# A change to a kernel

A Trainium2 kernel in raw Bass. Each change is traced through the code before it is run; then its result is given, and at the end why.

## The inputs

From the reference program:

~~~python
D_MODEL = 1024
BATCH = 1
SEQ = 1024
DEPTH = 2
N_MIXERS = 2
N_CONV_LAYERS = (DEPTH + N_MIXERS - 1) // N_MIXERS
N_MLA_LAYERS = DEPTH // N_MIXERS
CONV_WIDTH = 3
N_HEADS = 8
Q_LORA_RANK = 384
KV_LORA_RANK = 256
QK_NOPE_DIM = 128
QK_ROPE_DIM = 64
QK_HEAD_DIM = QK_NOPE_DIM + QK_ROPE_DIM
V_HEAD_DIM = 128
LATENT_DIM = Q_LORA_RANK + KV_LORA_RANK + QK_ROPE_DIM
ROPE_THETA = 10000.0
Q_BLOCK = 128
N_GROUPS = 8
EXPERTS_PER_GROUP = 8
N_EXPERTS = N_GROUPS * EXPERTS_PER_GROUP
TOP_K = 2
D_FF_EXPERT = 384
MOE_BLOCK = 128
RMS_EPS = 1e-6
MAX_POS_OFFSET = 1024
kernel_name = 'hybrid_conv_mla_hier_moe_encoder'
_drawn_inputs = setup_inputs
def setup_inputs(seed: int = 0) -> dict:
    key = jax.random.key(seed)
    ks = iter(jax.random.split(key, 32))
    f32 = jnp.float32
    def w(shape, fan_in):
        return jax.random.normal(next(ks), shape, f32) * (fan_in ** -0.5)
    def gain(shape):
        return 1.0 + 0.02 * jax.random.normal(next(ks), shape, f32)
    x = jax.random.normal(next(ks), (BATCH, SEQ, D_MODEL), f32)
    offsets = jax.random.randint(next(ks), (BATCH, 1), 0, MAX_POS_OFFSET, dtype=jnp.int32)
    positions = offsets + jnp.arange(SEQ, dtype=jnp.int32)[None, :]
    nc, nm, L = N_CONV_LAYERS, N_MLA_LAYERS, DEPTH
    return {
        'x': x,
        'positions': positions,
        'conv_norm_w': gain((nc, D_MODEL)),
        'conv_w_in': w((nc, D_MODEL, 3 * D_MODEL), D_MODEL),
        'conv_k': w((nc, CONV_WIDTH, D_MODEL), CONV_WIDTH),
        'conv_w_out': w((nc, D_MODEL, D_MODEL), D_MODEL),
        'mla_norm_w': gain((nm, D_MODEL)),
        'mla_w_down': w((nm, D_MODEL, LATENT_DIM), D_MODEL),
        'mla_q_lat_norm': gain((nm, Q_LORA_RANK)),
        'mla_kv_lat_norm': gain((nm, KV_LORA_RANK)),
        'mla_w_q_up': w((nm, Q_LORA_RANK, N_HEADS * QK_HEAD_DIM), Q_LORA_RANK),
        'mla_w_kv_up': w((nm, KV_LORA_RANK, N_HEADS * (QK_NOPE_DIM + V_HEAD_DIM)), KV_LORA_RANK),
        'mla_q_head_norm': gain((nm, QK_HEAD_DIM)),
        'mla_k_head_norm': gain((nm, QK_HEAD_DIM)),
        'mla_w_out': w((nm, N_HEADS * V_HEAD_DIM, D_MODEL), N_HEADS * V_HEAD_DIM),
        'ffn_norm_w': gain((L, D_MODEL)),
        'router_w_group': w((L, D_MODEL, N_GROUPS), D_MODEL),
        'router_b_group': 0.01 * jax.random.normal(next(ks), (L, N_GROUPS), f32),
        'router_w_expert': w((L, D_MODEL, N_EXPERTS), D_MODEL),
        'router_b_expert': 0.01 * jax.random.normal(next(ks), (L, N_EXPERTS), f32),
        'exp_w_gate': w((L, N_EXPERTS, D_MODEL, D_FF_EXPERT), D_MODEL),
        'exp_w_up': w((L, N_EXPERTS, D_MODEL, D_FF_EXPERT), D_MODEL),
        'exp_w_down': w((L, N_EXPERTS, D_FF_EXPERT, D_MODEL), D_FF_EXPERT),
    }
def setup_inputs(seed=0):
    import zlib
    import numpy as np
    out = dict(_drawn_inputs(seed))
    spreads = {}
    factors = {'mla_norm_w': 8.0,
     'mla_q_lat_norm': 8.0,
     'mla_kv_lat_norm': 8.0,
     'mla_q_head_norm': 8.0,
     'mla_k_head_norm': 8.0,
     'router_b_group': 5.728,
     'router_b_expert': 4.174}
    for name, (base, spread) in spreads.items():
        noise = np.random.default_rng([zlib.crc32(name.encode()), seed]).standard_normal(out[name].shape)
        drawn = base * np.exp(spread * noise) if base else spread * noise
        out[name] = __import__('jax').numpy.asarray(drawn.astype(out[name].dtype))
    for name, factor in factors.items():
        out[name] = (out[name] * factor).astype(out[name].dtype)
    return out
~~~

## The kernel

This version passes the check below. Parts that the changes do not touch are left out, as marked.

~~~python
from contextlib import ExitStack
import numpy as np
import concourse.bass as bass
from concourse import mybir
F32 = mybir.dt.float32
I32 = mybir.dt.int32
BF16 = mybir.dt.bfloat16
F32R = mybir.dt.float32r
ALU = mybir.AluOpType
ACT = mybir.ActivationFunctionType
X = mybir.AxisListType.X
P = 128
D, S = 1024, 1024
# ... lines 14 to 49 left out
class Core:
    def __init__(self, nc, ins, out, ctx):
# ... lines 52 to 66 left out
        self.before = sb("before", [P, P], BF16)
        self.ones = sb("ones", [P, P], BF16)
# ... lines 69 to 89 left out
        self.arena = sb("arena", [P, self.arena_words])
# ... lines 91 to 94 left out
        self.both = self.typed("both", at + piece.at[0], [P, NT, NE], BF16)
# ... lines 96 to 109 left out
        self.ps = ctx.enter_context(nc.psum_tensor("ps", [P, 8, BANK], F32))
        self.h_rows = nc.dram_tensor("h_rows", [S, D], F32, kind="Internal").ap()
        self.y_rows = nc.dram_tensor("y_rows", [2 * S, D], F32, kind="Internal").ap()
    def typed(self, name, at, shape, dt, place=None):
        place = self.arena_at if place is None else place
        t = self.nc.alloc_sbuf_tensor_at(name, shape, dt, offset=place + 4 * at)
        return t[tuple(slice(None) for _ in shape)]
# ... lines 117 to 139 left out
class Sems:
    def __init__(self, nc, tag):
        self.nc, self.tag, self.all = nc, tag, []
    def __call__(self, name):
        s = self.nc.alloc_semaphore(f"{self.tag}_{name}")
# ... lines 145 to 149 left out
class Norm:
    def __init__(self, c, sems, which, route, banks, logit_bank=None, split=None):
# ... lines 152 to 154 left out
        def sems(name):
            return named(f"{name}_{which}")
# ... lines 157 to 194 left out
        act.activation(row, xt, ACT.Copy, scale=c.rstd[:, t:t + 1]).then_inc(self.rows_ready, 1)
# ... lines 196 to 272 left out
    def dve_route(self, dve, t):
# ... lines 274 to 319 left out
        tt(c.both[:, ts, :], c.chosen[:, 0, ts, :], c.chosen[:, 1, ts, :], ALU.add, False)
# ... lines 321 to 327 left out
        for u in (t, t + 1):
            tt(c.earlier[:, u + 1, :], c.earlier[:, u, :], c.both[:, u, :], ALU.add)
        assert step.n == self.ROUTE_STEPS, step.n
    ROUTE_STEPS = 35
class ExpertWeights:
    SPARE_AT = 23568
    def __init__(self, c, layer):
# ... lines 335 to 339 left out
        self.gate_up = [self.piece(2, KD * FF) for _ in range(2)]
        for i in range(2):
            self.gate_up.append(c.typed(f"gate_up{layer}_{i}", i * words, [P, 2, KD * FF], F32, c.hT_at))
# ... lines 343 to 501 left out
def conv_phase(c, experts, places):
# ... lines 503 to 554 left out
    with nc.Block() as block:
        @block.sync
        def _(sp):
# ... lines 558 to 597 left out
        def _(pool):
            step = Chain(pool, consts)
            step.mark(pool.memset(c.ident[:, :], 0.0))
            step.mark(pool.memset(c.ones[:, :], 1.0))
            step.mark(pool.memset(ones_f, 1.0))
            step.mark(pool.memset(c.before[:, :], 1.0))
# ... lines 604 to 616 left out
            step.mark(pool.affine_select(out=c.before[:, :], in_=c.before[:, :], compare_op=ALU.is_gt, fill=0.0,
# ... lines 618 to 646 left out
        def _(act):
# ... lines 648 to 700 left out
        def _(dve):
# ... lines 702 to 762 left out
        def _(pe):
# ... lines 764 to 865 left out
def moe_phase(c, layer, experts, places=None):
# ... lines 867 to 940 left out
    with nc.Block() as block:
        @block.sync
        def _(sp):
# ... lines 944 to 963 left out
        def _(pool):
# ... lines 965 to 1016 left out
        def _(act):
# ... lines 1018 to 1061 left out
        def _(dve):
# ... lines 1063 to 1174 left out
                with dve.Fori(0, NE // 2 - 1) as pair:
                    e = pair * 2
                    for slot in range(2):
                        expert_x(g0 + e + slot + 1, 1 - slot)
                        expert_h(g0 + e + slot, slot)
                expert_x(g0 + NE - 1, 1)
                expert_h(g0 + NE - 2, 0)
                expert_h(g0 + NE - 1, 1)
            if not last:
                make_gates(step)
                places.dve_low(dve)
        @block.tensor
        def _(pe):
            for s in (x_turned, gate_up_products, h_turned):
                pe.sem_inc(s, AHEAD)
            pe.sem_inc(y_products, DOWN_AHEAD)
            tok = c.ps[:, 0, :]
            pe.matmul(tok, c.before[:, :], c.both[:, :, :].rearrange("p t e -> p (t e)"), start=True, stop=False)
            pe.matmul(tok, c.ones[:, :], earlier[:, 0:NT, :].rearrange("p t e -> p (t e)"),
                      start=False, stop=True).then_inc(counted, 1)
            pe.matmul(c.ps[:, 1, 0:NE], c.ones[:, :], earlier[:, NT, :], start=True, stop=True).then_inc(counted, 1)
            def index_products(r):
                for n in range(2 * NT):
                    if n % NT == 0:
                        pe.wait_ge(onehot_ready, 2 * r + n // NT + 1)
                    for part in range(2):
                        last_ = pe.matmul(c.ps[:, IDX_BANK, FF:FF + NE], onehot[:, n, :],
                                          coded[:, n // NT, n % NT, part, :], start=(n + part == 0),
                                          stop=(n == 2 * NT - 1 and part == 1))
                last_.then_inc(idx_products, 1)
            def spread_gates(r):
                pe.wait_ge(gates_coded, r + 1)
                for n in range(2 * NT):
                    for part in range(GATE_PARTS):
                        last_ = pe.matmul(c.ps[:, IDX_BANK, FF + NE:FF + 2 * NE], onehot[:, n, :],
                                          gate_coded[:, n // NT, n % NT, part, :], start=(n + part == 0),
                                          stop=(n == 2 * NT - 1 and part == GATE_PARTS - 1))
                last_.then_inc(gate_products, 1)
            index_products(0)
            count = rounds(pe)
            pe.wait_ge(cleared, 1)
            def turn_x(g, slot):
                pe.wait_ge(gather_done[slot], g * 8 + (16 - 8 * slot))
                pe.wait_ge(xT_ready, g + free(0))
                rows = gathered[:, slot, :].rearrange("p (m j) -> p j m", j=4)
                for j in range(4):
                    last_ = pe.transpose(c.ps[:, slot, j * P:(j + 1) * P], rows[:, j, :], c.ident[:, :])
                last_.then_inc(x_turned, 1)
            def gate_and_up(g, slot, w_slot):
                pe.wait_ge(xT_ready, g + done(0))
                pe.wait_ge(w_gate_up_loaded[w_slot], g * 8 + (32 - 8 * w_slot))
                pe.wait_ge(gate_up_copied, g + free(0))
                for half in range(2):
                    for j in range(4):
                        for i, row in enumerate((0, RANKS)):
                            last_ = pe.matmul(c.ps[row:row + RANKS, 2 + slot, 0:FF], xT[:, slot, j, half, :],
                                              w_gate_up[w_slot][:, i, (4 * half + j) * FF:(4 * half + j + 1) * FF],
                                              start=(half + j == 0), stop=(half == 1 and j == 3))
                last_.then_inc(gate_up_products, 1)
            def turn_h(g, slot):
                pe.wait_ge(gate_up_copied, g + done(0))
                pe.wait_ge(hidden_ready, g + free(0))
                rows = gate_up[:, slot, :].rearrange("p (m j) -> p j m", j=KF)
                for j in range(KF):
                    last_ = pe.transpose(c.ps[:, 4 + slot, j * P:(j + 1) * P], rows[:, j, :], c.ident[:, :])
                last_.then_inc(h_turned, 1)
            def down(g, slot, w_slot):
                pe.wait_ge(hidden_ready, g + done(0))
                pe.wait_ge(w_down_loaded[w_slot], g * 4 + (16 - 4 * w_slot))
                pe.wait_ge(y_copied, g + free(0))
                for j in range(KF):
                    for half in range(2):
                        last_ = pe.matmul(c.ps[half * RANKS:(half + 1) * RANKS, 6 + slot, :], hidden[:, slot, j, :],
                                          w_down[w_slot][:, j, half * BANK:(half + 1) * BANK],
                                          start=(j == 0), stop=(j == KF - 1))
                last_.then_inc(y_products, 1)
            with pe.Fori(0, count) as r:
                g0 = r * NE
                def expert(g, n):
                    gate_and_up(g, n % 2, n % GU_SLOTS)
# ... lines 1255 to 1260 stand in the diff
                pe.wait_ge(gate_up_copied, g0 + free(1))
                if last:
                    spread_gates(r)
                index_products(r + 1)
                turn_h(g0, 0)
                with pe.Fori(0, NE // GU_SLOTS - 1) as turn:
                    for n in range(1, GU_SLOTS + 1):
                        expert(g0 + turn * GU_SLOTS + n, n)
                for e in range(NE - GU_SLOTS + 1, NE - 1):
                    expert(g0 + e, e)
                if last:
                    down(g0 + NE - 2, 0, DOWN_SLOTS - 2)
                    gate_and_up(g0 + NE - 1, 1, GU_SLOTS - 1)
                else:
                    gate_and_up(g0 + NE - 1, 1, GU_SLOTS - 1)
                    down(g0 + NE - 2, 0, DOWN_SLOTS - 2)
                turn_h(g0 + NE - 1, 1)
                down(g0 + NE - 1, 1, DOWN_SLOTS - 1)
    sems.all += experts.sems.all
    sems.clear()
def attention_phase(c, experts, places):
    nc, ins = c.nc, c.ins
    sems = Sems(nc, "mla")
    piece = c.carve(c.whole_arena)
    latT = piece(KQ + KKV, S)
    w_q = piece(2, KQ, QD)
    w_kv = piece(2, KKV, NOPE + VD)
    heads_at = (KQ + KKV) * S + 2 * (KQ * QD + KKV * (NOPE + VD))
    K_SETS = 3
    k_split = c.typed("k_split", heads_at, [P, 2, K_SETS, S], F32R)
    q_split = c.typed("q_split", heads_at + 2 * K_SETS * S, [P, 2, 2, S], F32R)
    v_at = heads_at + (2 * K_SETS + 4) * S
    V_RING = 3 * NT
    v_split = c.typed("v_split", v_at, [P, V_RING, 2, VD], F32R)
    V_FIRST = 12
    raw_early = c.whole_arena[:, v_at + 20 * 2 * VD:v_at + 20 * 2 * VD + 2 * (QD + NOPE + VD)].rearrange(
        "p (i m) -> p i m", i=2)
    assert places.RING_AT + 2 * D == v_at + V_FIRST * 2 * VD
    assert v_at + 20 * 2 * VD + 2 * (QD + NOPE + VD) <= places.EARLY_AT
    probsT = c.typed("probsT", v_at + 2 * V_RING * VD, [P, 2, NT, 2 * P], F32R)
    piece = c.carve(c.whole_arena[:, v_at + 2 * V_RING * VD + 4 * NT * P:])
    piece_t, rope_gain = places.piece_t, places.rope_gain
    lat_gain, qk_gain = places.lat_gain, places.qk_gain
    rows_words = c.rows[:, :, :].rearrange("p a d -> p (a d)")
    rows_early = rows_words.rearrange("p (i j m) -> p i j m", i=NT, j=4)
    piece_r = c.carve(rows_words[:, 2 * D:])
    k_rope = piece_t(NT, ROPE)
    cos_q = piece_t(NT, ROPE)
    sin_q = piece_t(NT, ROPE)
    q_k_rows = piece_r(2, 4, P)
    raw = piece_r(2, QD + NOPE + VD)
    junk = (piece_t(QD + NOPE), c.logits[:, :, :].rearrange("p t n -> p (t n)")[:, 0:QD + NOPE])
    rot = piece(4, ROPE)
    head_sumsq = piece_t(2, 2)
    head_sum2 = piece_t(2, 2)
    head_var = piece_t(2, 2)
    head_rstd = piece_t(2, 2)
    k_rope_sumsq = piece_t(NT, 2)
    row_max = piece_t(2, 2)
    minus_max = piece_t(2, 1)
    row_sum = piece_t(2, 1)
    row_rec = piece_t(2, 1)
    lat_sumsq = piece_t(NT, 2)
    lat_var = piece_t(NT, 3)
    lat_rstd = piece_t(NT, 3)
    eps_var = piece_t(NT, 1)
    early_piece = c.carve(c.whole_arena[:, places.EARLY_AT:])
    lat_rows = early_piece(2, QL + KVL)
    k_raw = early_piece(NT, ROPE)
    pos_f = early_piece(NT)
    inv_freq = early_piece(ROPE // 2)
    angle = early_piece(NT, ROPE // 2)
    turns_ = early_piece(NT, ROPE // 2)
    sine = early_piece(NT, ROPE // 2)
    cosine = early_piece(NT, ROPE // 2)
    k_tmp = early_piece(NT, ROPE)
    k_tmp2 = early_piece(NT, ROPE)
    hT_split, w_lat_high, w_lat_low = places.hT_split, places.w_high, places.w_low
    w_out = c.arena[:, 0:KD * D].rearrange("p (h k d) -> p h k d", h=2, k=KD)
    w_out_high = c.typed("mla_w_out_high", KD * D, [P, 2, KD, BANK], F32R)
# ... lines 1341 to 1422 left out
    with nc.Block() as block:
        @block.sync
        def _(sp):
# ... lines 1426 to 1447 left out
        def _(pool):
# ... lines 1449 to 1489 left out
        def _(act):
# ... lines 1491 to 1607 left out
        def _(dve):
# ... lines 1609 to 1817 left out
        def _(pe):
# ... lines 1819 to 1983 left out
~~~

## The check

Each version is built for the chip and then run in the instruction-level simulator with its race detector on. The run must end, and the outputs must be finite and agree with the reference within bounds. A version can fail by a data race, a semaphore race, a deadlock, NaN or inf, wrong values, a read of memory that it has not written, or a refusal by the build. The simulator fills memory that was never written with NaN and refuses most reads of bytes that still belong to an earlier tile.

## Change 1, to the kernel above

~~~diff
--- before.py
+++ after.py
@@ -1255,6 +1255,8 @@
                     turn_x(g + 1, (n + 1) % 2)
                     down(g - 1, (n - 1) % 2, (n - 1) % DOWN_SLOTS)
                     turn_h(g, n % 2)
+                for _ in range(48):
+                    pe.matmul(c.ps[:, 4, 0:P], c.before[:, :], c.ones[:, :], start=True, stop=True)
                 turn_x(g0, 0)
                 gate_and_up(g0, 0, 0)
                 turn_x(g0 + 1, 1)
~~~

### Trace

1. The diff has one hunk, in `moe_phase`, PE stream, inside `with pe.Fori(0, count) as r:`, after `def expert` and before `turn_x(g0, 0)`. It adds 48 matmuls with stationary `c.before` and moving `c.ones`, writing `c.ps[:, 4, 0:P]` (bank 4, bytes 0 to 511 of 2048, all four quadrants), each `start=True, stop=True`. No semaphore is waited on or incremented, and no existing line moves.

2. Operands. `before` and `ones` are both `[P, P], BF16`, in tensors of their own outside the arena. K is 128, M is 128, N is 128, and the output is fp32 of 512 bytes within one bank. The same pair serves already in `pe.matmul(tok, c.before...)` and `pe.matmul(tok, c.ones...)`. They are written by Pool in the conv block (`memset`, then `affine_select`), before this block begins. Values are 0 or 1, so the products are finite counts up to 128. No printed line of this block writes either tensor.

3. Who uses bank 4? `turn_h(g, slot)` writes `4 + slot`, so bank 4 holds even experts, columns 0 to 383. `turn_x` uses banks 0 and 1, `gate_and_up` 2 and 3, `down` 6 and 7. The last reader of bank 4 for an expert fills `hidden[:, slot]` and its progress is `hidden_ready`; its lines are left out.

4. Round 0. Earlier PE writes in the block are bank 0, bank 1 and `IDX_BANK`. No `turn_h` has run, so the transposed-hidden reader has nothing in bank 4: it needs `h_turned` from `turn_h(g0, 0)`, which follows the fillers on PE. Conv readers belong to an earlier block.

5. Round 1, g0 = NE = 64. The last bank 4 write in round 0 is `turn_h(62, 0)`, in `expert(g0 + e, e)` for e = 62, the last value of `range(NE - GU_SLOTS + 1, NE - 1)`. Could its reader still be at work? `down(g0 + NE - 2, 0, ...)` first executes `pe.wait_ge(hidden_ready, g + done(0))` with g = 62, in both the `last` and the other branch. It needs `hidden[:, 0]` complete, which is bank 4's evacuation. Afterwards `turn_h(63, 1)` writes bank 5 only, and `down(63, 1, ...)` waits for that too. Thus bank 4 is drained before the next round's fillers. A middle or last round has the same offsets in g0.

6. Could the fillers damage a later group? Their `start=True` clears the has_written bits of bank 4. The next writer is `turn_h(g0, 0)`, whose transposes restart the data; the fillers leave no open group there. Matmuls start and complete in program order, by the Trainium skill's PSUM page, so a filler cannot land on top of the transposes. The bank's reads come behind `h_turned`, incremented on the last transpose, after all fillers.

7. Is `IDX_BANK` equal to 4? That would matter: `index_products(0)` runs just before the loop and its DVE-side reader is not awaited before the fillers; the collision rule is per bank and quadrant, so columns 384 to 447 would not help. The constant is in left-out lines. The columns `FF:FF + NE` and `FF + NE:FF + 2 * NE` fit the tail of banks 2 to 5. The guard before `index_products(r + 1)` is `pe.wait_ge(gate_up_copied, g0 + free(1))`, the wait `gate_and_up(g0 + 1, 1)` would need for bank 3. For bank 4 or 5 that wait would add nothing, since step 5 shows those banks drained at the round's end. The printed wait therefore indicates bank 3, and the fillers do not touch it.

8. Semaphores. The fillers come before `turn_x(g0, 0)`, whose waits on `gather_done` and `xT_ready` stay. Every increment rides on `last_` of a helper, each of which assigns `last_` itself, so no increment moves. No wait depends on the number of PE instructions. The fillers cannot block, so no cycle arises.

9. Neighbours. Before the fillers in round 0 is `pe.wait_ge(cleared, 1)`; in later rounds `down(63, 1, ...)` on bank 7. Neither shares bank 4. The loop grows by 48 Python-unrolled matmuls, with no new SBUF or PSUM space.

10. Weighing. The output is discarded and seems meant to keep the array busy while the gather runs. The riskiest access is the bank 4 write in round 1 against the reader of expert 62; `pe.wait_ge(hidden_ready, g + done(0))` in `down` closes it. The remaining doubt is the unseen value of `IDX_BANK`, which the guard indicates is 3. The forecast is that the version passes.

Verdict before the run: it passes the check (chance of passing: 87 in 100).

### Result

The version passed the check. It also gave the right result on a Trainium2 chip.

## Why change 1 passed

A near version failed with a data race:

~~~text
RaceCondition: Single-core race (core 0)
READ(both_49) without proper synchronization with prior op WRITE(arena) that updates weights0_down_loaded2 to 16, but this READ only waited on weights0_down_loaded2 >= 0. The prior op is SDMA packets on HWDGE queue of SP (qSPDynamicHW) engines 0,1,2,3,4,5,6,7,8,9,10,11,12,13,14,15 (#74 on engine 0).
Prior Instruction I-2556 :  SP DMACopy out=[dt.float32@arena_set+23568:[[28300, 128], [1, 3072]]] in=[dt.float32@in_exp_w_down_set+786432:[[3072, 128], [1, 3072]]] queue=qSPDynamicHW mode=Copy oob_is_err=True cce_op=AluOpType.bypass single_packet=False ant_dge_precooked=True  update:S[weights0_down_loaded2]+=16
[cut]
~~~

From that version to this one:

~~~diff
--- before.py
+++ after.py
@@ -1256,7 +1256,6 @@
                     down(g - 1, (n - 1) % 2, (n - 1) % DOWN_SLOTS)
                     turn_h(g, n % 2)
-                for _ in range(12):
-                    pe.matmul(c.ps[:, 4, :], c.before[:, :], c.both[:, :, :].rearrange("p t e -> p (t e)"),
-                              start=True, stop=True)
+                for _ in range(48):
+                    pe.matmul(c.ps[:, 4, 0:P], c.before[:, :], c.ones[:, :], start=True, stop=True)
                 turn_x(g0, 0)
                 gate_and_up(g0, 0, 0)
~~~

The fillers run at the top of every round, after the counting matmuls, so their operands must still be intact there. `c.ones` and `c.before` are made with `sb(...)`, apart from `self.arena`, and no printed line of `moe_phase` writes them. That is what `pe.matmul(c.ps[:, 4, 0:P], c.before[:, :], c.ones[:, :], ...)` relies on.

The near version used `c.both` as moving operand. `both` is placed by `self.typed("both", at + piece.at[0], ...)`, an arena placement. The message names READ(both_49) against the SP DMACopy into `arena_set+23568`, 3072 words per partition, which updates `weights0_down_loaded2`; 23568 equals `SPARE_AT`. The down weights thus reuse the bytes of `both`, and the late read had waited only for `weights0_down_loaded2 >= 0`. The deciding rule, from the message, is that a read needs ordering against that DMA write. In the printed PE stream of `moe_phase` the passing kernel reads `both` once, in the `tok` matmul; the next matmul increments `counted`. What orders SP's load behind it is in lines left out.

The write side holds too. `turn_h` of even experts owns bank 4, and `down` waits `pe.wait_ge(hidden_ready, g + done(0))` before a round ends. The Trainium skill's PSUM page says matmuls complete in program order, so the fillers precede the transposes of `turn_h(g0, 0)`.

The trace in hindsight. The forecast was right. Step 2 decided it: both operands lie outside the arena. It did not ask which neighbouring operands would be unsafe there, which the near run shows. Step 8 is false in "Every increment rides on `last_` of a helper": `counted` is incremented directly on two matmuls, and `pe.sem_inc` adds AHEAD and DOWN_AHEAD; none of these moves. Step 7 inferred bank 3 for `IDX_BANK` from a guard, a guess on an unprinted constant; the pass shows no reported conflict in the simulator, but does not name the bank. Steps 3 and 5 rested on the left-out reader of bank 4 and on unprinted `done`; the pass supports them in the simulator, and the chip run gave the right result.

To carry over. When filler matmuls are added inside a later loop, check for each operand whether its bytes lie in a reused arena and which DMA overwrites them after their last original read, as well as who drains the target bank.
